# A change to a kernel

A Trainium2 kernel in Tile. Each change is traced through the code before it is run; then its result is given, and at the end why.

## The inputs

From the reference program:

~~~python
D_MODEL = 1024
BATCH = 1
SEQ = 1024
DEPTH = 1
N_META = 16
CHUNK = 128
META_PAD = (-N_META) % CHUNK
RET_HEADS = 8
RET_DK = 64
RET_DV = 128
RET_QK_W = RET_HEADS * RET_DK
RET_V_W = RET_HEADS * RET_DV
MLA_HEADS = 8
MLA_Q_RANK = 384
MLA_KV_RANK = 256
MLA_NOPE = 64
MLA_ROPE = 32
MLA_DV = 64
MLA_QK = MLA_NOPE + MLA_ROPE
D_FF = ((-(-8 * D_MODEL // 3) + 255) // 256) * 256
ROPE_BASE = 10000.0
RMS_EPS = 1e-6
GN_EPS = 1e-5
SPLIT_SIZES = (RET_QK_W, RET_QK_W, RET_V_W, RET_V_W, MLA_Q_RANK, MLA_KV_RANK, MLA_ROPE, D_MODEL, D_MODEL)
SPLIT_IDX = tuple(int(s) for s in np.cumsum(SPLIT_SIZES)[:-1])
D_IN = int(sum(SPLIT_SIZES))
kernel_name = "hybrid_retention_mla_gated_encoder"
_drawn_inputs = setup_inputs
def setup_inputs(seed: int = 0) -> dict:
    key = jax.random.key(seed)
    ks = jax.random.split(key, 24)
    f32 = jnp.float32
    def nrm(k, shape, fan_in):
        return jax.random.normal(k, shape, f32) * (fan_in ** -0.5)
    def gain(k, shape):
        return 1.0 + 0.02 * jax.random.normal(k, shape, f32)
    h_idx = jnp.arange(RET_HEADS, dtype=f32)
    gamma = 1.0 - 2.0 ** (-5.0 - h_idx)
    decay_base = jnp.log(-jnp.log(gamma))
    return {
        'x': jax.random.normal(ks[0], (BATCH, SEQ, D_MODEL), f32),
        'meta_tokens': jax.random.normal(ks[1], (N_META, D_MODEL), f32),
        'norm_mix_w': gain(ks[2], (DEPTH, D_MODEL)),
        'w_in': nrm(ks[3], (DEPTH, D_MODEL, D_IN), D_MODEL),
        'ret_decay_fwd': decay_base[None] + 0.05 * jax.random.normal(ks[4], (DEPTH, RET_HEADS), f32),
        'ret_decay_bwd': decay_base[None] + 0.05 * jax.random.normal(ks[5], (DEPTH, RET_HEADS), f32),
        'ret_gn_w': gain(ks[6], (DEPTH, RET_V_W)),
        'w_ret_out': nrm(ks[7], (DEPTH, RET_V_W, D_MODEL), RET_V_W),
        'mla_q_norm_w': gain(ks[8], (DEPTH, MLA_Q_RANK)),
        'w_uq': nrm(ks[9], (DEPTH, MLA_Q_RANK, MLA_HEADS * MLA_QK), MLA_Q_RANK),
        'mla_kv_norm_w': gain(ks[10], (DEPTH, MLA_KV_RANK)),
        'w_uk': nrm(ks[11], (DEPTH, MLA_KV_RANK, MLA_HEADS * MLA_NOPE), MLA_KV_RANK),
        'w_uv': nrm(ks[12], (DEPTH, MLA_KV_RANK, MLA_HEADS * MLA_DV), MLA_KV_RANK),
        'w_mla_out': nrm(ks[13], (DEPTH, MLA_HEADS * MLA_DV, D_MODEL), MLA_HEADS * MLA_DV),
        'w_o': nrm(ks[14], (DEPTH, D_MODEL, D_MODEL), D_MODEL),
        'norm_ffn_w': gain(ks[15], (DEPTH, D_MODEL)),
        'w_ffn_gate': nrm(ks[16], (DEPTH, D_MODEL, D_FF), D_MODEL),
        'w_ffn_up': nrm(ks[17], (DEPTH, D_MODEL, D_FF), D_MODEL),
        'w_ffn_down': nrm(ks[18], (DEPTH, D_FF, D_MODEL), D_FF),
        'norm_final_w': gain(ks[19], (D_MODEL,)),
    }
def setup_inputs(seed=0):
    import zlib
    import numpy as np
    out = dict(_drawn_inputs(seed))
    spreads = {}
    factors = {'norm_mix_w': 3.718,
     'ret_gn_w': 7.971,
     'mla_q_norm_w': 8.0,
     'mla_kv_norm_w': 8.0,
     'norm_ffn_w': 12.805,
     'norm_final_w': 8.057}
    for name, (base, spread) in spreads.items():
        noise = np.random.default_rng([zlib.crc32(name.encode()), seed]).standard_normal(out[name].shape)
        drawn = base * np.exp(spread * noise) if base else spread * noise
        out[name] = __import__('jax').numpy.asarray(drawn.astype(out[name].dtype))
    for name, factor in factors.items():
        out[name] = (out[name] * factor).astype(out[name].dtype)
    return out
~~~

## The kernel

This version passes the check below. Parts that the changes do not touch are left out, as marked.

~~~python
from contextlib import ExitStack
import numpy as np
import concourse.bass as bass
import concourse.tile as tile
from concourse import mybir
from concourse.masks import make_identity
F32 = mybir.dt.float32
F32R = mybir.dt.float32r
AF = mybir.ActivationFunctionType
ALU = mybir.AluOpType
AX = mybir.AxisListType
PSUM = bass.MemoryType.PSUM
DRAM = bass.MemoryType.DRAM
P = 128
NS, NT, NO = 3, 3, 2
D = 1024
S = 1024
NM = 16
L = S + NM
H = 8
KT = D // P
NB = S // P
# ... lines 23 to 25 left out
NAMES = ("11", "t2", "t3", "n1", "21", "t4", "22")
# ... lines 27 to 32 left out
C_MIX, C_FFN, C_FIN, C_GN, C_QN, C_KVN = 0, 8, 16, 24, 32, 35
NCOL = 37
def build(nc, tc, A, out):
# ... lines 36 to 38 left out
    def mk(pl, shape, tag, dt=F32):
        count[0] += 1
        name = f"{tag}_{count[0]}"
        n = int(np.prod(shape[1:]))
        if n % LINE == 0:
            return pl.tile(list(shape), dt, tag=tag, name=name)
        t = pl.tile([shape[0], -(-n // LINE) * LINE], dt, tag=tag, name=name)[:, :n]
        return t if len(shape) == 2 else t.rearrange("p (a b) -> p a b", b=shape[2])
    def fill(pl, n):
        pool.memset(mk(pl, (P, n), "fill"), 0.0)
    def sb(ctx, name, bufs=1, side=None, space=None):
        kw = {"reuse_waits": "tile"}
        if side:
            kw["side"] = side
        if space is not None:
            kw["space"] = space
            if space == DRAM:
                kw = {"space": space}
        return ctx.enter_context(tc.tile_pool(name=name, bufs=bufs, **kw))
    load = nc.sync.dma_start
    store = nc.sync.dma_start
    def f(t):
        return t.bitcast(F32)
    cp = sb(top, "const")
    dram = sb(top, "scratch", space=DRAM)
    warm = mk(cp, (P, 1), "warm")
    pool.memset(warm, 0.0)
    act.activation(warm, warm, AF.Exp)
    ident = mk(cp, (P, P), "ident")
    make_identity(nc, ident)
# ... lines 69 to 74 left out
    cols = mk(cp, (P, NCOL), "cols")
    load(cols, A["cols"])
    rstd = mk(cp, (P, NB + 1), "rstd")
    rst2 = mk(cp, (P, NB + 1), "rst2")
    sq_c = mk(cp, (P, NB + 1), "sq_c")
    skv_c = mk(cp, (P, NB + 1), "skv_c")
    z_d = mk(dram, (4, 8, P, 512), "z_d")
    r_d = mk(dram, (KT, P, S), "r_d")
    s_d = mk(dram, (KT, P, S), "s_d")
    g_d = mk(dram, (KT, P, S), "g_d")
    rg_d = mk(dram, (H, P, S), "rg_d")
    v_d = mk(dram, (H, P, S), "v_d")
# ... lines 87 to 92 stand in the diff
    f_d = mk(dram, (11, 7, P, 512), "f_d")
    def column(c):
        return cols[:, c : c + 1]
    def weights(pl, src, n, tag="w", rawpool=None):
        raw = mk(rawpool or pl, (P, n), tag + "r")
        load(raw, src)
        hi = mk(pl, (P, n), tag + "h", F32R)
        lo = mk(pl, (P, n), tag + "l", F32R)
        act.copy(hi, raw)
        dve.tensor_sub(lo, raw, f(hi))
        return hi, lo
    def mm3(ps, sh, sl, mh, ml, start, stop):
        pe.matmul(ps, sh, mh, start=start, stop=False)
        pe.matmul(ps, sh, ml, start=False, stop=False)
        pe.matmul(ps, sl, mh, start=False, stop=stop)
    def gemm(ps, w, xs, kt, lo, n):
        wh, wl = w
        for k in range(kt):
            ks = slice(k * P, (k + 1) * P)
            xh, xl = xs[k]
            mm3(ps, wh[:, ks], wl[:, ks], xh[:, lo : lo + n], xl[:, lo : lo + n], k == 0, k == kt - 1)
    def slot(pl, dt=F32):
        return mk(pl, (P, 512), "slot", dt)
    def split(t, ph, plo):
        hi, lo = slot(ph, F32R), slot(plo, F32R)
        act.copy(hi, t)
        dve.tensor_sub(lo, t, f(hi))
        return hi, lo
# ... lines 121 to 128 left out
    def spread(pspool, tag, dst, col, blocks, lo=0):
# ... lines 130 to 140 left out
    def seven(pools, srcs, blocks, meta=None):
# ... lines 142 to 151 left out
        side = {"11": a11, "t2": s2, "t3": a21, "n1": s1, "21": a12, "t4": a22, "22": s2}
        banks, w, begun = {}, {}, []
        def prod(b, qs=range(nq)):
            k = BANK[b]
            begins = k not in banks
            if begins:
                banks[k] = mk(pm_, (P, 512), "mm")
            ps = banks[k]
            if not len(qs):
                return ps
            if b not in w:
                if b == "22":
                    pool.tensor_sub(s2, s2, a12)
                hi, low = slot(wh_, F32R)[:, :n], slot(wl_, F32R)[:, :n]
                act.copy(hi, side[b])
                dve.tensor_sub(low, side[b], f(hi))
                w[b] = hi, low
            wh, wl = w[b]
            for q in qs:
                ks = slice(q * P, q * P + P)
                xh, xl = blocks[q][b]
                for i, (sw, sx) in enumerate(((wh, xh), (wh, xl), (wl, xh))):
                    pe.matmul(ps, sw[:, ks], sx, start=begins and q == qs[0] and i == 0,
                              stop=q == nq - 1 and i == 2, skip_group_check=True)
                if meta and b in meta[1]:
                    c, stat = meta[1][b]
                    for sw in (wh, wl):
                        pe.matmul(meta[0][:48, c : c + P], stat[q], sw[:, ks], start=not begun,
                                  stop=False, skip_group_check=True)
                        begun.append(1)
            return ps
        return prod
    def seven_out(prod, pl, post, rest=None):
        rest = rest or {}
        r = [rest.get(b, range(4)) for b in NAMES]
        e, v = slot(pl), slot(pl)
        act.copy(e, prod("11", r[0]))
        dve.tensor_add(e, prod("t2", r[1]), e)
        dve.tensor_add(v, prod("t3", r[2]), e)
        dve.tensor_sub(v, v, prod("n1", r[3]))
        post("22", v)
        post("11", prod("21"))
        t = slot(pl)
        dve.tensor_add(t, prod("t4"), e)
        post("21", t)
        dve.tensor_sub(e, e, prod("22"))
        post("12", e)
    def half(name):
        return slice(0, 512) if name[1] == "1" else slice(512, 1024)
    right, right2 = ExitStack(), ExitStack()
# ... lines 202 to 226 stand in the diff
        def win(i):
            return [A["w_in"][i, b] for b in range(4)]
        def side_copy(name, t):
            if name != "11":
                return t
            g = slot(cr)
            act.copy(g, t)
            return g
        def rg_post(j):
# ... lines 236 to 294 stand in the diff
        M1 = {"11": (0, ume), "21": (0, umo)}
        M2 = {"n1": (P, ume), "t4": (P, umx)}
        def meta_sum(ps, lo, n):
            t = slot(cr)[:NM, :n]
            act.copy(t, ps[32:48, lo : lo + n])
            dve.tensor_add(t, ps[0:NM, lo : lo + n], t)
            return t
# ... lines 302 to 317 stand in the diff
        def squares(c):
            for k in range(KT):
                t = slot(xl)
                load(t, A["xT"][k, :, c * 512 : c * 512 + 512])
                if k == 0:
                    act.square(ss[c], t)
                else:
                    act.square(t, t)
                    pool.tensor_add(ss[c], ss[c], t)
        def input_norm():
            t = slot(xl)[:, : KT * NM]
            load(t, A["xm"])
            act.square(t, t)
            dve.tensor_reduce(ssm, t.rearrange("p (k t) -> p t k", t=NM), axis=AX.X, op=ALU.add)
            ps = mk(pc, (P, 512), "mm")
# ... lines 333 to 335 left out
            def fin(n, bs):
                act.activation(rst2[:n, bs], ps[:n, bs], AF.Sqrt, bias=eps_c[:n], scale=1.0 / D)
# ... lines 338 to 340 left out
            spread(pc, "mm", rstd_b, rstd, list(range(NB + 1)))
            for c in range(2):
                for t in (cosf, sinf):
                    dve.tensor_mul(t[:, c * 512 : c * 512 + 512], t[:, c * 512 : c * 512 + 512], rstd_b[:, c * 512 : c * 512 + 512])
        def decays():
            idx = slot(xl)
            load(idx, A["idx"][:, : 4 * P])
            idc = mk(rt, (P, 3), "idc")
            load(idc, A["idx"][:, 4 * P :])
            load(dec, A["dec"].broadcast_to([P, 2 * H]))
            act.activation(dec, dec, AF.Exp)
# ... lines 352 to 366 stand in the diff
            act.activation(gch[0:64], dec[0:64, 0:H], AF.Exp, scale=float(P))
            act.activation(gch[64:128], dec[64:128, H : 2 * H], AF.Exp, scale=float(P))
        def project_v(j):
            ps = mk(pm, (P, 512), "mm")
            def post(name, t):
                g = side_copy(name, t)
# ... lines 373 to 379 stand in the diff
            t = meta_sum(ps, 0, 256)
            for h in range(2):
                store(vm_d[2 * j + h], t[:, h * P : h * P + P])
        def project_rope(j, key):
            def post(name, t):
                cs = half(name)
                sw = slot(sr)
                for a, b in ((0, 32), (32, 0), (64, 96), (96, 64)):
                    act.copy(sw[a : a + 32], t[b : b + 32])
                g = slot(cr) if name == "11" else t
                if key:
                    dve.scalar_tensor_tensor(g, t, 0.125, cosf[:, cs], ALU.mult, ALU.mult)
                    dve.scalar_tensor_tensor(sw, sw, 0.125, sinf[:, cs], ALU.mult, ALU.mult)
                else:
                    dve.tensor_mul(g, t, cosf[:, cs])
                    dve.tensor_mul(sw, sw, sinf[:, cs])
                pool.tensor_add(g, g, sw)
                if key:
                    pool.tensor_mul(g, g, rstd_b[:, cs])
                store(qk_d[int(key), 2 * j + int(name[0]) - 1, :, cs], g)
            ps = mk(pm, (P, 512), "mm") if key else None
            seven_out(seven(w7, win((10 if key else 8) + j), U, (ps, M1 | M2) if key else None), cr, post)
            if key:
                x = meta_sum(ps, 0, 256).rearrange("t (h c) -> t h c", c=64)
                y = slot(cr)[:NM, :256].rearrange("t (h c) -> t h c", c=64)
                def table(i, lo, n):
                    return tm[:, i : i + 1, lo : lo + n].broadcast_to([NM, 4, n])
                dve.tensor_mul(y[:, :, 0:32], x[:, :, 32:64], table(1, 0, 32))
                dve.tensor_mul(y[:, :, 32:64], x[:, :, 0:32], table(1, 32, 32))
                dve.tensor_mul(x, x, table(0, 0, 64))
# ... lines 410 to 422 stand in the diff
            project_rope(j, True)
        a1.close()
        cw = sb(cc, "core", 1)
        ay = sb(cc, "ay", 6)
        def core_pair(p):
            rq, rk = mk(cw, (P, S), "rq"), mk(cw, (P, S), "rk")
            load(rk, qk_d[1, p])
# ... lines 430 to 435 stand in the diff
                    pe.transpose(ps[:, c, :], rk[:, (4 * g + c) * P : (4 * g + c + 1) * P], ident)
                for h in range(2):
                    hh = 2 * p + h
                    src = ps[:, :, h * 64 : h * 64 + 64]
                    act.mul(kw[:, 4 * g : 4 * g + 4, h, 0:64], src, kwf[:, hh : hh + 1])
                    dve.tensor_scalar(kw[:, 4 * g : 4 * g + 4, h, 64:128], src, kwb[:, hh : hh + 1], None, ALU.mult)
# ... lines 442 to 458 stand in the diff
            act.copy(st[0:64, 0, :], u0[:64, :P])
            pool.memset(st[64:128, NB - 1, :], 0.0)
            ups = [mk(pc, (P, 512), "mm").rearrange("p (c i) -> p c i", i=P) for g in range(2)]
            for c in range(NB):
                pe.matmul(ups[c // 4][:, c % 4, :], kw[:, c, h, :], v[:, c, :], start=True, stop=True)
            g64f, g64b = gch[0:64, hh : hh + 1], gch[64:128, hh : hh + 1]
            for c in range(NB - 1):
                dve.scalar_tensor_tensor(
                    st[0:64, c + 1, :], st[0:64, c, :], g64f, ups[c // 4][0:64, c % 4, :], ALU.mult, ALU.add)
                b = NB - 1 - c
                dve.scalar_tensor_tensor(
                    st[64:128, b - 1, :], st[64:128, b, :], g64b, ups[b // 4][64:128, b % 4, :], ALU.mult, ALU.add)
            for g in range(2):
                cs = slice(g * 512, g * 512 + 512)
                sil = slot(ay)
                load(sil, rg_d[hh, :, cs])
                pool.tensor_mul(sil, sil, rstd_b[:, cs])
                act.activation(sil, sil, AF.Silu)
                sc = mk(pc, (P, 512), "mm").rearrange("p (c i) -> p c i", i=P)
                for c in range(4):
# ... lines 479 to 485 stand in the diff
                    pe.matmul(y[:, c, :], a[:, c, :], v[:, b, :], start=True, stop=False)
                    pe.matmul(y[:, c, :], qw[:, b, :], st[:, b, :], start=False, stop=True)
                bn = mk(cw, (P, 4, 6), "bn")
                mv = mk(cw, (P, 4, 2), "mv")
                sd = mk(cw, (P, 4), "sd")
                for c in range(4):
                    dve.bn_stats(bn[:, c, :], y[:, c, :])
                    dve.bn_aggr(mv[:, c, :], bn[:, c, :])
                act.activation(sd, mv[:, :, 1], AF.Sqrt, bias=gneps_c)
                dve.reciprocal(sd, sd)
                yn = slot(ay).rearrange("p (c i) -> p c i", i=P)
                for c in range(4):
                    dve.tensor_scalar(yn[:, c, :], y[:, c, :], mv[:, c, 0:1], sd[:, c : c + 1], ALU.subtract, ALU.mult)
                yt = mk(pc, (P, 512), "mm")
                for c in range(4):
                    pe.transpose(yt[:, c * P : c * P + P], yn[:, c, :], ident)
                dve.scalar_tensor_tensor(sil, yt, column(C_GN + hh), sil, ALU.mult, ALU.mult)
                store(z_d[p, (0, 7, 4, 6)[2 * h + g]], sil)
        def z_sums(p):
            n1, t3, t2, t4 = [slot(ay) for _ in range(4)]
            for t, i in ((n1, 0), (t3, 7), (t2, 6), (t4, 4)):
                load(t, z_d[p, i])
            pool.tensor_sub(n1, n1, t3)
            pool.tensor_sub(t3, t2, t3)
            pool.tensor_add(t2, t2, n1)
            pool.tensor_sub(t4, t4, t2)
            for t, i in ((n1, 3), (t3, 2), (t2, 1), (t4, 5)):
                store(z_d[p, i], t)
        def gate_post(dst, m0):
            def post(name, t):
                cs = half(name)
                g = slot(cr) if name == "11" else t
                (dve if name == "11" else pool).tensor_mul(g, t, rstd_b[:, cs])
# ... lines 519 to 556 stand in the diff
            def fin(n, bs):
                dve.scalar_tensor_tensor(col[:n, bs], ps[:n, bs], 1.0 / (nk * P), rst2[:n, bs], ALU.mult, ALU.mult)
                act.activation(col[:n, bs], col[:n, bs], AF.Sqrt, bias=eps_c[:n])
                dve.reciprocal(col[:n, bs], col[:n, bs])
                dve.scalar_tensor_tensor(col[:n, bs], col[:n, bs], post, rstd[:n, bs], ALU.mult, ALU.mult)
# ... lines 562 to 571 stand in the diff
            dve.tensor_mul(sb_[32:48], ks[0:16], sa[0:16])
            dve.tensor_sub(ca[0:16], ca[0:16], sb_[0:16])
            dve.tensor_add(ca[32:48], ca[32:48], sb_[32:48])
            act.copy(kh, ca)
            dve.tensor_sub(ca, ca, f(kh))
# ... lines 577 to 618 stand in the diff
        wa = sb(right, "wa", 1, side="right")
        spread(pc, "mm", skv_b, skv_c, list(range(NB + 1)))
        qr_d = [[mk(dram, (P, S), f"qr{i}{j}") for j in range(2)] for i in range(2)]
        wx = []
        for i in range(2):
            raw = slot(wr1)[:, :384]
            load(raw, A["w_uq"][4 + i])
            hi, low = slot(wh1, F32R)[:, :384], slot(wl1, F32R)[:, :384]
            act.copy(hi, raw)
            dve.tensor_sub(low, raw, f(hi))
            wx.append((hi, low))
        for lo, n in RCH:
            c = slice(lo, lo + n)
            cm, sm = slot(cr), slot(cr)
            load(cm, A["cM"][:, c])
            load(sm, A["sM"][:, c])
            xx = []
            for i in range(2):
                ps = mk(pm, (P, 512), "mm")
                gemm(ps, wx[i], cq, 3, lo, n)
                xx.append(ps)
            for i in range(2):
# ... lines 641 to 644 left out
                hi = slot(cr, F32R)
# ... lines 646 to 649 left out
        def ret_post(j):
            def post(name, t):
                m, cs = 2 * j + int(name[0]) - 1, half(name)
                g = slot(cr)
                load(g, g_d[m, :, cs])
                dve.tensor_mul(g, t, g)
                store(r_d[m, :, cs], g)
# ... lines 657 to 659 left out
    with ExitStack() as c1:
# ... lines 661 to 667 left out
        w2 = sb(c1, "att2", 2)
        w4 = sb(c1, "att4", 4)
        qk_t = {}
        def heads_begin(p):
            wq = weights(wa, A["w_uq"][p], 384, "q")
            wk = weights(wa, A["w_uk"][p], 256, "k")
            for h in range(2):
                hh = 2 * p + h
# ... lines 676 to 684 left out
        def heads_k(p, wk, lo, n):
# ... lines 686 to 688 left out
            for h in range(2):
                k = qk_t[2 * p + h][1]
                hs = slice(64 * h, 64 * h + 64)
# ... lines 692 to 695 left out
        def heads_q(p, wq, lo, n):
# ... lines 697 to 699 left out
            for h in range(2):
                q = qk_t[2 * p + h][0]
                hs = slice(64 * h, 64 * h + 64)
# ... lines 703 to 709 left out
        def softmax(hh, qb, s, sums):
# ... lines 711 to 713 left out
            nm = mk(w4, (P, 1), "nm")
# ... lines 715 to 740 left out
        def inverse(hh, qc, sums):
# ... lines 742 to 748 left out
            lb = mk(w4, (64, 256), "lb")
            load(lb, l_d[hh, 2 * qc : 2 * qc + 2].rearrange("b i -> (b i)").unsqueeze(0).broadcast_to([64, 256]))
            return lb
        def mix_values(hh, qc, pt, lb):
# ... lines 753 to 761 left out
            hs = slice((hh % 2) * 64, (hh % 2) * 64 + 64)
# ... lines 763 to 769 left out
        for lo, n in ACH:
            heads_k(0, w0[1], lo, n)
        for lo, n in QCH:
# ... lines 773 to 775 left out
        def soft(unit, s):
            hh, qc = unit
# ... lines 778 to 781 left out
        with ExitStack() as c2:
            wv = sb(c2, "wv", 1)
            wuv = weights(wv, A["w_uv"], D, "v")
            for b in range(NB + 1):
# ... lines 786 to 788 left out
                for k in range(2):
                    ks = slice(k * 512, (k + 1) * 512)
# ... lines 791 to 796 left out
        ptp = sb(c1, "pt", 2)
        wnext, late, o_s = None, None, []
        def mix(what):
            if what:
                hh, qc, pt = what
                mix_values(hh, qc, pt, lb_t[hh, qc])
        for i, (hh, qc) in enumerate(units):
            nxt = units[i + 1] if i + 1 < len(units) else None
            pt = [mk(ptp, (P, NB + 1 - j, 256), t, F32R) for j, t in enumerate(("pth", "ptl"))]
# ... lines 806 to 824 left out
            if (hh, qc) in O_AT:
                g = O_AT.index((hh, qc))
                raw = slot(wr3)
# ... lines 828 to 841 left out
    with ExitStack() as c1:
# ... lines 843 to 850 left out
        pm = sb(c1, "ps_mm3", 7, space=PSUM)
# ... lines 852 to 854 left out
        def pieces(src, n):
            w = []
            for lo in range(0, n, 512):
                c = min(512, n - lo)
                raw = slot(wr3)
                load(raw[:, :c], src[:, lo : lo + c])
                hi, low = slot(wh3, F32R), slot(wl3, F32R)
# ... lines 862 to 865 left out
        def gemm_p(ps, w, xs, kt, c, cols=slice(0, 512)):
            for k in range(kt):
                wh, wl = w[k // 4]
                ks = slice((k % 4) * P, (k % 4) * P + P)
                xh, xl = xs[k][c]
                mm3(ps, wh[:, ks], wl[:, ks], xh[:, cols], xl[:, cols], k == 0, k == kt - 1)
        o = [o_s[2 * k : 2 * k + 2] for k in range(3)]
        o.append([split(o3[c], bt, bt) for c in range(2)])
# ... lines 874 to 890 left out
        def norm(c, cols, extra=None):
# ... lines 892 to 905 left out
        for c in range(2):
            for m in range(KT):
# ... lines 908 to 917 left out
                if c == 0:
                    h0[m] = hm
                    hi, lw = slot(bt, F32R), slot(bt, F32R)
# ... lines 921 to 923 left out
                elif m % 2 == 0:
                    g12, n1 = slot(xr), slot(xr)
# ... lines 926 to 928 left out
                else:
                    g22, t2 = slot(xr), slot(xr)
# ... lines 931 to 945 left out
        w7 = (wr3, ws3, wh3, wl3, pm)
        for j in range(11):
            sil = {}
            def gate_post(name, t):
                cs = slice(0, 512) if name[1] == "1" else slice(512, 1024)
                if name == "11":
                    g = slot(xr)
                    dve.tensor_mul(g, t, rs2_b[:, cs])
                else:
                    g = t
                    pool.tensor_mul(g, g, rs2_b[:, cs])
                act.activation(g, g, AF.Silu)
                pool.tensor_mul(g, g, rs2_b[:, cs])
                sil[name] = g
# ... lines 960 to 987 left out
        w7 = (wr3, ws3, wh3, wl3, pm)
# ... lines 989 to 1039 left out
        for m, lo, n in [(m, *e) for e in ((0, 512), (512, 256), (768, 256)) for m in range(KT)]:
# ... lines 1041 to 1078 left out
    rq, rk, rv, rg, wcq, wckv, wkr, wg1, wg2 = np.split(w_in, cut, axis=1)
# ... lines 1080 to 1132 left out
~~~

## The check

Each version is built for the chip and then run in the instruction-level simulator with its race detector on. The run must end, and the outputs must be finite and agree with the reference within bounds. A version can fail by a data race, a semaphore race, a deadlock, NaN or inf, wrong values, a read of memory that it has not written, or a refusal by the build. The simulator fills memory that was never written with NaN and refuses most reads of bytes that still belong to an earlier tile. Tile gives a tile its slot at its first write; tiles of one tag take their slots in the order in which the code first writes them, while other ready work may be reordered; a deadlock over slots is found when the kernel is built.

## Change 1, to the kernel above

~~~diff
--- before.py
+++ after.py
@@ -87,6 +87,9 @@
     vm_d = mk(dram, (H, NM, P), "vm_d")
     km_d = mk(dram, (2, NM, 256), "km_d")
     qk_d = mk(dram, (2, 4, P, S), "qk_d")
+    t_d = mk(dram, (16, P, P), "t_d")
+    cq_d = mk(dram, (3, 2, P, S), "cq_d")
+    ckv_d = mk(dram, (2, 2, P, L), "ckv_d")
     o_d = mk(dram, (4, P, S), "o_d")
     l_d = mk(dram, (H, NB, P), "l_d")
     h_d = mk(dram, (KT, 2, P, 512), "h_d")
@@ -202,25 +205,33 @@
     edge = sb(top, "edge", side="right").tile([P, 8], F32, tag="edge", name="edge")
     pool.memset(edge, 0.0)
     with ExitStack() as c1:
-        bt1 = sb(c1, "tokens", 4)
+        rfill = sb(right, "rfill", 1, side="right")
+        fill(rfill, 32)
+        mid = ExitStack()
+        bta = sb(mid, "tokens_a", 4, side="right")
+        mp = sb(mid, "misc", 1, side="right")
+        btb = sb(c1, "tokens_b", 4)
         wr1, ws1 = sb(c1, "w1r", 5), sb(c1, "w1s", 2)
         wh1, wl1 = sb(c1, "w1h", 3), sb(c1, "w1l", 3)
         cr = sb(c1, "c1", 6)
         pm = sb(c1, "ps_mm", 5, space=PSUM)
         pc = sb(c1, "ps_core", 3, space=PSUM)
         w7 = (wr1, ws1, wh1, wl1, pm)
-        mid = ExitStack()
-        mp = sb(mid, "misc")
         rstd_b = mk(mp, (P, L), "rstd_b")
+        lss = mk(mp, (P, L), "lss")
         um = mk(mp, (P, KT, 48), "um", F32R)
         umd = mk(mp, (P, 4, 48), "umd", F32R)
+        places = [bta]
+        def block(nm):
+            pl = places[0] if nm in ("11", "t2") else btb
+            return [mk(pl, (P, 512), t + nm, F32R) for t in "hl"]
         def bsplit(nm, t):
-            hi, lo = mk(bt1, (P, 512), "h" + nm, F32R), mk(bt1, (P, 512), "l" + nm, F32R)
+            hi, lo = block(nm)
             act.copy(hi, t)
             dve.tensor_sub(lo, t, f(hi))
             return hi, lo
         def bscale(nm, t, col):
-            hi, lo = mk(bt1, (P, 512), "h" + nm, F32R), mk(bt1, (P, 512), "l" + nm, F32R)
+            hi, lo = block(nm)
             act.mul(hi, t, col)
             dve.scalar_tensor_tensor(lo, t, col, f(hi), ALU.mult, ALU.subtract)
             return hi, lo
@@ -236,59 +247,89 @@
             def post(name, t):
                 store(rg_d[2 * j + int(name[0]) - 1, :, half(name)], side_copy(name, t))
             return post
+        def rest_out(group, pl):
+            for prod, e, post in group:
+                dve.tensor_add(e, prod("t2"), e)
+            vs = [slot(pl) for _ in group]
+            for (prod, e, post), v in zip(group, vs):
+                dve.tensor_add(v, prod("t3"), e)
+            for (prod, e, post), v in zip(group, vs):
+                dve.tensor_sub(v, v, prod("n1"))
+                post("22", v)
+            for prod, e, post in group:
+                t = slot(pl)
+                dve.tensor_add(t, prod("t4"), e)
+                post("21", t)
+            for prod, e, post in group:
+                dve.tensor_sub(e, e, prod("22"))
+                post("12", e)
         U = [{} for _ in range(4)]
+        hold = sb(c1, "hold", 3)
         with ExitStack() as c2:
-            xp, hold = sb(c2, "x", 7), sb(c2, "hold", 8)
-            wf = sb(c2, "wfirst", 8)
+            xp, wf = sb(c2, "x", 15), sb(c2, "wfirst", 6)
             def xload(k, c):
                 t = slot(xp)
                 load(t, A["xT"][k, :, c * 512 : c * 512 + 512])
                 return t
-            kept = []
+            def col(k):
+                return column(C_MIX + k)
+            def wfirst(src, ph, plo):
+                raw = slot(wr1)
+                load(raw, src)
+                return split(raw, ph, plo)
+            def products(ps, w, b, q, begins):
+                ks = slice(q * P, q * P + P)
+                for i, (sw, sx) in enumerate(((w[0], U[q][b][0]), (w[0], U[q][b][1]), (w[1], U[q][b][0]))):
+                    pe.matmul(ps, sw[:, ks], sx, start=begins and i == 0, stop=q == 3 and i == 2, skip_group_check=True)
+            banks = [mk(pm, (P, 512), "mm") for _ in range(4)]
+            x11, x21, wa11, es = [], [], [], []
+            for i in range(4):
+                x11.append(xload(2 * i, 0))
+                wa11.append(wfirst(win(i)[0], wf if i < 3 else wh1, wf if i < 3 else wl1))
+                U[i]["11"] = bscale("11", x11[i], col(2 * i))
+                for q in range(i):
+                    products(banks[i], wa11[i], "11", q, q == 0)
+                for j in range(i + 1):
+                    products(banks[j], wa11[j], "11", i, i == 0)
+            for i in range(4):
+                es.append(slot(hold if i < 3 else cr))
+                act.copy(es[i], banks[i])
+                x21.append(xload(2 * i + 1, 0))
+                U[i]["21"] = bscale("21", x21[i], col(2 * i + 1))
+            for i in range(4):
+                w = wfirst(win(i)[3], wh1, wl1)
+                for q in range(4):
+                    products(banks[i], w, "21", q, False)
+                rg_post(i)("11", banks[i])
+            xm = slot(cr)[:, : KT * NM].rearrange("p (k t) -> p k t", t=NM)
+            load(xm, A["xm"].rearrange("p (k t) -> p k t", t=NM))
+            dve.tensor_mul(xm, xm, cols[:, C_MIX : C_MIX + KT].unsqueeze(2).broadcast_to([P, KT, NM]))
+            xd = slot(cr)[:, : 4 * NM].rearrange("p (k t) -> p k t", t=NM)
+            x4 = xm.rearrange("p (q a) t -> p q a t", a=2)
+            dve.tensor_sub(xd, x4[:, :, 1, :], x4[:, :, 0, :])
+            for dst, src in ((um, xm), (umd, xd)):
+                pool.memset(f(dst), 0.0)
+                act.copy(dst[:, :, 0:NM], src)
+                dve.tensor_sub(dst[:, :, 32:48], src, f(dst)[:, :, 0:NM])
+            x12, x22, t4 = [], [], []
             for q in range(4):
-                w1, w2 = column(C_MIX + 2 * q), column(C_MIX + 2 * q + 1)
-                x11 = xload(2 * q, 0)
-                if q == 0:
-                    pa = seven((wr1, ws1, wf, wf, pm), win(0), U)
-                x12, x22 = xload(2 * q, 1), xload(2 * q + 1, 1)
-                if q == 0:
-                    pb = seven((wr1, ws1, wh1, wl1, pc), win(1), U)
-                g12, n1, g22, t2 = slot(cr), slot(cr), slot(hold), slot(hold)
-                U[q]["11"] = bscale("11", x11, w1)
-                act.mul(g12, x12, w1)
-                dve.scalar_tensor_tensor(n1, x11, w1, g12, ALU.mult, ALU.subtract)
-                act.mul(g22, x22, w2)
-                pool.tensor_add(t2, g22, n1)
+                x12.append(xload(2 * q, 1))
+                x22.append(xload(2 * q + 1, 1))
+                act.mul(x12[q], x12[q], col(2 * q))
+                dve.scalar_tensor_tensor(x11[q], x11[q], col(2 * q), x12[q], ALU.mult, ALU.subtract)
+                act.mul(x22[q], x22[q], col(2 * q + 1))
+                t2 = slot(cr)
+                dve.tensor_add(t2, x22[q], x11[q])
                 U[q]["t2"] = bsplit("t2", t2)
-                pool.tensor_sub(g12, g22, g12)
-                U[q]["t3"] = bsplit("t3", g12)
-                U[q]["n1"] = bsplit("n1", n1)
-                for b in NAMES[:3]:
-                    pa(b, [q])
-                    pb(b, [q])
-                pa("n1", [q])
-                kept.append((g22, t2))
-            x21 = [xload(2 * q + 1, 0) for q in range(4)]
+                dve.scalar_tensor_tensor(x21[q], x21[q], col(2 * q + 1), t2, ALU.mult, ALU.subtract)
             for q in range(4):
-                U[q]["21"] = bscale("21", x21[q], column(C_MIX + 2 * q + 1))
-            for q in range(4):
-                g22, t2 = kept[q]
-                dve.scalar_tensor_tensor(t2, x21[q], column(C_MIX + 2 * q + 1), t2, ALU.mult, ALU.subtract)
-                U[q]["t4"] = bsplit("t4", t2)
-            for q in range(4):
-                U[q]["22"] = bsplit("22", kept[q][0])
-            seven_out(pa, cr, rg_post(0), {b: () for b in NAMES[:4]})
-            seven_out(pb, cr, rg_post(1), {b: () for b in NAMES[:3]})
-        xm = slot(cr)[:, : KT * NM].rearrange("p (k t) -> p k t", t=NM)
-        load(xm, A["xm"].rearrange("p (k t) -> p k t", t=NM))
-        dve.tensor_mul(xm, xm, cols[:, C_MIX : C_MIX + KT].unsqueeze(2).broadcast_to([P, KT, NM]))
-        xd = slot(cr)[:, : 4 * NM].rearrange("p (k t) -> p k t", t=NM)
-        x4 = xm.rearrange("p (q a) t -> p q a t", a=2)
-        dve.tensor_sub(xd, x4[:, :, 1, :], x4[:, :, 0, :])
-        for dst, src in ((um, xm), (umd, xd)):
-            pool.memset(f(dst), 0.0)
-            act.copy(dst[:, :, 0:NM], src)
-            dve.tensor_sub(dst[:, :, 32:48], src, f(dst)[:, :, 0:NM])
+                dve.tensor_sub(x12[q], x22[q], x12[q])
+                U[q]["t3"] = bsplit("t3", x12[q])
+            for nm, t in (("n1", x11), ("t4", x21), ("22", x22)):
+                for q in range(4):
+                    U[q][nm] = bsplit(nm, t[q])
+            rest_out([(seven(w7, win(0), U), es[0], rg_post(0)),
+                      (seven((wr1, ws1, wh1, wl1, pc), win(1), U), es[1], rg_post(1))], cr)
         ume = [um[:, 2 * q, :] for q in range(4)]
         umo = [um[:, 2 * q + 1, :] for q in range(4)]
         umx = [umd[:, q, :] for q in range(4)]
@@ -302,16 +343,13 @@
         cc, a1 = ExitStack(), ExitStack()
         tb = sb(cc, "tables")
         dec = mk(tb, (P, 2 * H), "dec")
-        dmat = [mk(tb, (P, P), f"dmat{h}") for h in range(H)]
-        tf = [mk(tb, (P, P), f"tf{p}") for p in range(4)]
-        tbk = [mk(tb, (P, P), f"tbk{p}") for p in range(4)]
         kwf, kwb, kwm, gch = [mk(tb, (P, H), t) for t in ("kwf", "kwb", "kwm", "gch")]
         rt = sb(a1, "rope")
         cosf, sinf = mk(rt, (P, S), "cosf"), mk(rt, (P, S), "sinf")
         tm = mk(rt, (NM, 2, 64), "tm")
         ss = [mk(rt, (P, 512), f"ss{c}") for c in range(2)]
         ssm = mk(rt, (P, NM), "ssm")
-        xl, sr, ve = sb(a1, "xl", 4), sb(a1, "swap", 3), sb(a1, "ve", 4)
+        xl, sr = sb(a1, "xl", 6), sb(a1, "swap", 3)
         load(cosf, A["cR"])
         load(sinf, A["sR"])
         load(tm, A["tR"].rearrange("t (a c) -> t a c", a=2))
@@ -352,15 +390,23 @@
             dve.tensor_scalar(dec, dec, -1.0, None, ALU.mult)
             ip, im = idx[:, 0:P], idx[:, P : 2 * P]
             rowf, rowb = idx[:, 2 * P : 3 * P], idx[:, 3 * P : 4 * P]
+            dts = [slot(xl) for _ in range(2)]
             for h in range(H):
                 lf, lb = dec[:, h : h + 1], dec[:, H + h : H + h + 1]
-                t = dmat[h]
+                t = dts[h // 4][:, (h % 4) * P : (h % 4) * P + P]
                 dve.tensor_scalar(t, ip, lf, None, ALU.mult)
                 dve.scalar_tensor_tensor(t, im, lb, t, ALU.mult, ALU.add)
                 act.activation(t, t, AF.Exp)
+                store(t_d[h], t)
+            tts = [slot(xl), slot(sr)]
+            for h in range(H):
                 hs = slice((h % 2) * 64, (h % 2) * 64 + 64)
-                act.activation(tf[h // 2][hs], rowf[hs], AF.Exp, scale=lf[hs])
-                act.activation(tbk[h // 2][hs], rowb[hs], AF.Exp, scale=lb[hs])
+                for t, row, o in ((tts[0], rowf, 0), (tts[1], rowb, H)):
+                    c = slice((h // 2) * P, (h // 2) * P + P)
+                    act.activation(t[hs, c], row[hs], AF.Exp, scale=dec[hs, o + h : o + h + 1])
+            for p in range(4):
+                for i in range(2):
+                    store(t_d[8 + 4 * i + p], tts[i][:, p * P : p * P + P])
             for t, i, o, n in ((kwf, 0, 0, P), (kwb, 1, H, P), (kwm, 2, 0, NM)):
                 dve.tensor_scalar(t[:n], dec[:n, o : o + H], idc[:n, i : i + 1], None, ALU.mult)
                 act.activation(t[:n], t[:n], AF.Exp)
@@ -373,7 +419,7 @@
                 pt = mk(pc, (P, 512), "mm")
                 for i in range(4):
                     pe.transpose(pt[:, i * P : i * P + P], g[:, i * P : i * P + P], ident)
-                vv = slot(ve)
+                vv = slot(cr)
                 act.copy(vv, pt)
                 store(v_d[2 * j + int(name[0]) - 1, :, half(name)], vv)
             seven_out(seven(w7, win(4 + j), U, (ps, M1 | M2)), cr, post)
@@ -410,13 +456,12 @@
                 dve.tensor_add(x, x, y)
                 dve.tensor_scalar(x, x, rst2[:NM, NB : NB + 1], 0.125, ALU.mult, ALU.mult)
                 store(km_d[j], x.rearrange("t h c -> t (h c)"))
+        rest_out([(seven(w7, win(2), U), es[2], rg_post(2))], cr)
+        squares(0)
+        rest_out([(seven(w7, win(3), U), es[3], rg_post(3))], cr)
+        squares(1)
         project_v(0)
-        squares(0)
-        project_v(1)
-        squares(1)
-        project_v(2)
         input_norm()
-        project_v(3)
         decays()
         for j in range(2):
             project_rope(j, False)
@@ -430,6 +475,9 @@
             load(rq, qk_d[0, p])
             kw = mk(cw, (P, NB, 2, P), "kw")
             km = mk(cw, (NM, 2, 64), "km")
+            tf, tbk = mk(cw, (P, P), "tf"), mk(cw, (P, P), "tbk")
+            load(tf, t_d[8 + p])
+            load(tbk, t_d[12 + p])
             for g in range(2):
                 ps = mk(pc, (P, 512), "mm").rearrange("p (c i) -> p c i", i=P)
                 for c in range(4):
@@ -442,17 +490,19 @@
             load(km, km_d[p // 2, :, (p % 2) * P : (p % 2) * P + P].rearrange("t (h c) -> t h c", c=64))
             for h in range(2):
                 act.mul(km[:, h, :], km[:, h, :], kwm[:NM, 2 * p + h : 2 * p + h + 1])
-            return rq, rk, kw, km
-        def core(p, h, rq, rk, kw, km):
+            return rq, rk, kw, km, tf, tbk
+        def core(p, h, rq, rk, kw, km, tf, tbk):
             hh = 2 * p + h
+            dmat = mk(cw, (P, P), "dmat")
+            load(dmat, t_d[hh])
             hs = slice(h * 64, h * 64 + 64)
             v, vm = mk(cw, (P, NB, P), "v"), mk(cw, (NM, P), "vm")
             load(v, v_d[hh].rearrange("p (c e) -> p c e", e=P))
             load(vm, vm_d[hh])
             qw = mk(cw, (P, NB, P), "qw")
             rq3 = rq[hs].rearrange("p (c i) -> p c i", i=P)
-            pool.tensor_mul(qw[0:64], rq3, tf[p][hs].unsqueeze(1).broadcast_to([64, NB, P]))
-            pool.tensor_mul(qw[64:128], rq3, tbk[p][hs].unsqueeze(1).broadcast_to([64, NB, P]))
+            pool.tensor_mul(qw[0:64], rq3, tf[hs].unsqueeze(1).broadcast_to([64, NB, P]))
+            pool.tensor_mul(qw[64:128], rq3, tbk[hs].unsqueeze(1).broadcast_to([64, NB, P]))
             st = mk(cw, (P, NB, P), "st")
             u0 = mk(pc, (P, 512), "mm")
             pe.matmul(u0[:64, :P], km[:, h, :], vm, start=True, stop=True)
@@ -479,7 +529,7 @@
                     t = slice((4 * g + c) * P, (4 * g + c + 1) * P)
                     pe.matmul(sc[:, c, :], rk[hs, t], rq[hs, t], start=True, stop=True)
                 a = slot(ay).rearrange("p (c i) -> p c i", i=P)
-                dve.tensor_mul(a, sc, dmat[hh].unsqueeze(1).broadcast_to([P, 4, P]))
+                dve.tensor_mul(a, sc, dmat.unsqueeze(1).broadcast_to([P, 4, P]))
                 y = mk(pc, (P, 512), "mm").rearrange("p (c i) -> p c i", i=P)
                 for c in range(4):
                     b = 4 * g + c
@@ -519,38 +569,21 @@
                 act.activation(g, g, AF.Sigmoid)
                 store(dst[m0 + int(name[0]) - 1, :, cs], g)
             return post
-        fillers = [(2, rg_post(2)), (3, rg_post(3))]
-        fillers += [(12 + i, gate_post(g_d if i < 4 else s_d, 2 * (i % 4))) for i in range(8)]
-        def filler():
-            if fillers:
-                i, post = fillers.pop(0)
-                seven_out(seven(w7, win(i), U), cr, post)
-        for p in range(4):
-            t = core_pair(p)
-            for h in range(2):
-                core(p, h, *t)
-                filler()
-            z_sums(p)
-        while fillers:
-            filler()
-        cc.close()
-        ap = sb(right, "latent", 1, side="right")
-        cq = [(mk(ap, (P, S), f"cqh{k}", F32R), mk(ap, (P, S), f"cql{k}", F32R)) for k in range(3)]
-        ckv = [tuple(mk(ap, (P, 1152), f"ck{j}{k}", F32R)[:, :L] for j in "hl") for k in range(2)]
         kr_d = [mk(dram, (48, L), f"kr{j}") for j in range(2)]
-        lp = sb(mid, "lat")
-        lsl = sb(mid, "lat2", 2)
-        lss = mk(lp, (P, L), "lss")
-        def latent_part(t, c, hi, low, col, first):
-            act.mul(hi[:, c], t, col)
-            dve.scalar_tensor_tensor(low[:, c], t, col, f(hi)[:, c], ALU.mult, ALU.subtract)
+        def latent_part(t, c, dst, col, first):
+            n = c.stop - c.start
+            hi = slot(cr, F32R)[:, :n]
+            act.mul(hi, t, col)
             if first:
                 act.square(lss[:, c], t)
             else:
-                n = c.stop - c.start
                 q = slot(cr)[:, :n]
                 act.square(q, t)
                 pool.tensor_add(lss[:, c], lss[:, c], q)
+            lo = slot(cr)[:, :n]
+            dve.scalar_tensor_tensor(lo, t, col, f(hi), ALU.mult, ALU.subtract)
+            store(dst[0][:, c], f(hi))
+            store(dst[1][:, c], lo)
         def latent_norm(col, nk, post, blocks):
             ps = mk(pc, (P, 512), "mm")
             token_sums(ps, lss, 0, blocks)
@@ -562,10 +595,10 @@
             both(fin, blocks)
         def shared_key(ks, c):
             n = c.stop - c.start
-            ca, sa = slot(lsl)[:48, :n], slot(lsl)[:48, :n]
+            ca, sa = slot(ay)[:48, :n], slot(ay)[:48, :n]
             load(ca, A["cM"][:48, c])
             load(sa, A["sM"][:48, c])
-            sb_, kh = slot(cr)[:48, :n], slot(cr, F32R)[:48, :n]
+            sb_, kh = slot(ay)[:48, :n], slot(ay, F32R)[:48, :n]
             dve.tensor_mul(ks, ks, rstd_b[:48, c])
             dve.tensor_mul(ca, ks, ca)
             dve.tensor_mul(sb_[0:16], ks[32:48], sa[32:48])
@@ -577,42 +610,71 @@
             store(kr_d[0][:, c], f(kh))
             store(kr_d[1][:, c], ca)
         tail = slice(S, L)
-        ps = mk(pm, (P, 512), "mm")
-        def kv_post(name, t):
-            k = int(name[0]) - 1
-            latent_part(t, half(name), *ckv[k], column(C_KVN + k), name in ("11", "22"))
-        seven_out(seven(w7, win(20), U, (ps, M1 | M2)), cr, kv_post)
-        t = meta_sum(ps, 0, 256)
-        pt = mk(pc, (P, 512), "mm")
-        for k in range(2):
-            pe.transpose(pt[:, k * NM : k * NM + NM], t[:, k * P : k * P + P], ident[:NM, :NM])
-            latent_part(pt[:, k * NM : k * NM + NM], tail, *ckv[k], column(C_KVN + k), k == 0)
-        latent_norm(skv_c, 2, 1.0, range(NB + 1))
-        def q_post(name, t):
-            k = int(name[0]) - 1
-            latent_part(t, half(name), *cq[k], column(C_QN + k), name in ("11", "22"))
-        seven_out(seven(w7, win(21), U), cr, q_post)
-        ps = mk(pm, (P, 512), "mm")
-        def qr_post(name, t):
-            if name[0] == "1":
-                latent_part(t, half(name), *cq[2], column(C_QN + 2), False)
-            else:
-                shared_key(t[:48], half(name))
-        seven_out(seven(w7, win(22), U, (ps, M2)), cr, qr_post)
-        t = meta_sum(ps, P, 48)
-        pt = mk(pc, (P, 512), "mm")
-        pe.transpose(pt[:48, :NM], t, ident[:NM, :NM])
-        ks = slot(cr)[:48, :NM]
-        act.copy(ks, pt[:48, :NM])
-        shared_key(ks, tail)
-        latent_norm(sq_c, 3, 96.0**-0.5, range(NB))
-        mid.close()
+        def project_kv():
+            ps = mk(pm, (P, 512), "mm")
+            def post(name, t):
+                k = int(name[0]) - 1
+                latent_part(t, half(name), ckv_d[k], column(C_KVN + k), name in ("11", "22"))
+            seven_out(seven(w7, win(20), U, (ps, M1 | M2)), cr, post)
+            t = meta_sum(ps, 0, 256)
+            pt = mk(pc, (P, 512), "mm")
+            for k in range(2):
+                pe.transpose(pt[:, k * NM : k * NM + NM], t[:, k * P : k * P + P], ident[:NM, :NM])
+                latent_part(pt[:, k * NM : k * NM + NM], tail, ckv_d[k], column(C_KVN + k), k == 0)
+            latent_norm(skv_c, 2, 1.0, range(NB + 1))
+        def project_q():
+            def post(name, t):
+                k = int(name[0]) - 1
+                latent_part(t, half(name), cq_d[k], column(C_QN + k), name in ("11", "22"))
+            seven_out(seven(w7, win(21), U), cr, post)
+        def project_key():
+            ps = mk(pm, (P, 512), "mm")
+            def post(name, t):
+                if name[0] == "1":
+                    latent_part(t, half(name), cq_d[2], column(C_QN + 2), False)
+                else:
+                    shared_key(t[:48], half(name))
+            seven_out(seven(w7, win(22), U, (ps, M2)), cr, post)
+            t = meta_sum(ps, P, 48)
+            pt = mk(pc, (P, 512), "mm")
+            pe.transpose(pt[:48, :NM], t, ident[:NM, :NM])
+            ks = slot(cr)[:48, :NM]
+            act.copy(ks, pt[:48, :NM])
+            shared_key(ks, tail)
+            latent_norm(sq_c, 3, 96.0**-0.5, range(NB))
+        def project_gates(i):
+            seven_out(seven(w7, win(12 + i), U), cr, gate_post(g_d if i < 4 else s_d, 2 * (i % 4)))
+        fillers = [lambda p=p: project_v(p) for p in (1, 2, 3)] + [project_kv, project_q, project_key]
+        fillers += [lambda i=i: project_gates(i) for i in range(8)]
+        for p in range(4):
+            t = core_pair(p)
+            for h in range(2):
+                core(p, h, *t)
+                fillers.pop(0)()
+            z_sums(p)
+        while len(fillers) > 2:
+            fillers.pop(0)()
+        cc.close()
+        places[0] = sb(c1, "z_a", 4)
         Z = [{} for _ in range(4)]
-        for i, nm in enumerate(NAMES):
+        def z_split(nm):
             for q in range(4):
                 raw = slot(cr)
-                load(raw, z_d[q, i])
+                load(raw, z_d[q, NAMES.index(nm)])
                 Z[q][nm] = bsplit(nm, raw)
+        z_split("11")
+        fillers.pop(0)()
+        z_split("t2")
+        fillers.pop(0)()
+        for nm in NAMES[2:]:
+            z_split(nm)
+        mid.close()
+        ap = sb(right, "latent", 1, side="right")
+        cq = [(mk(ap, (P, S), f"cqh{k}", F32R), mk(ap, (P, S), f"cql{k}", F32R)) for k in range(3)]
+        ckv = [tuple(mk(ap, (P, 1152), f"ck{j}{k}", F32R)[:, :L] for j in "hl") for k in range(2)]
+        for dst, src in [(t, cq_d[k][j]) for k in range(3) for j, t in enumerate(cq[k])] + [
+                (t, ckv_d[k][j]) for k in range(2) for j, t in enumerate(ckv[k])]:
+            load(f(dst), src)
         swp = sb(right, "skv", 1, side="right")
         skv_b = mk(swp, (P, L), "skv_b")
         fill(swp, 112)
~~~

### Trace

1. The hunks in order.
- Hunk 1: new DRAM scratch `t_d` (16,P,P), `cq_d` (3,2,P,S), `ckv_d` (2,2,P,L), all F32.
- Hunk 2: token blocks split over `bta` (right side, tags h11, l11, ht2, lt2) and `btb`; `mp` moves right; `lss` moves into `mp`; `block()` picks the pool through `places[0]`.
- Hunk 3: `rest_out`; `hold` with 3 bufs in `c1`; `xp` 15, `wf` 6; four `banks` of `pm`, tag "mm"; the "11" and "21" products of groups 0 to 3 made by hand; in-place work on x tiles.
- Hunk 4: `dmat`, `tf`, `tbk` leave `tb`; `xl` 6; pool `ve` removed.
- Hunk 5: `decays` writes into `xl`/`sr` slots and stores to `t_d`.
- Hunk 6: `vv` comes from `cr`.
- Hunk 7: `rest_out` for groups 2, 3; only `project_v(0)` stays early.
- Hunks 8 to 10: `tf`, `tbk`, `dmat` loaded from `t_d` into `cw`.
- Hunk 11: `latent_part` stores hi and lo to DRAM; old fillers removed.
- Hunk 12: `shared_key` takes four `ay` slots.
- Hunk 13: projections become fillers; pool `z_a`; `load(f(dst), src)` into F32R tiles `cq`, `ckv`.

2. Hand-made products. Trip i=0: `products(banks[0], wa11[0], "11", 0, True)` starts bank 0. Trip i=1: q=0 on bank 1 with `q == 0` true starts it, then j=0,1 add q=1 with begins false. Trip i=3: q=0..2 on bank 3, then q=3 on banks 0..3. Each bank gets q=0..3 once, started once. `act.copy(es[i], banks[i])` saves the "11" product, then "21" accumulates with begins false. The Trainium skill, PSUM page, states that the last-matmul flag has no effect on the bits and that a synchronised read in mid-group is allowed. `post("11", prod("21"))` in `seven_out` implies "21" shares the bank of "11". `BANK` is left out. Weight index `win(i)[3]` for "21": `side` maps "21" to `a12`, and the order of `srcs` is in lines 142 to 151, which are not printed.

3. Token algebra. `x12[q]` = g12; `x11[q]` = x11·w1 − g12 = n1; `x22[q]` = g22; t2 = g22 + n1; `x21[q]` = x21·w2 − t2 = t4; `x12[q]` = g22 − g12 = t3. Each equals the removed lines term by term. `rest_out` repeats `seven_out` without the "11" and "21" products.

4. Slots of `xp` (15). x11 ×4, x21 ×4, then x12/x22 pairs: `x22[3]` is tile 16 and needs one tile freed. Last readers: `x12[0]` is read last by `bsplit("t3", x12[0])`, after `dve.tensor_sub(x12[0], x22[0], x12[0])`. That line follows, in code, the q=3 trip, whose `dve.tensor_add(t2, x22[3], x11[3])` needs tile 16. Does this cycle? `tensor_sub` on `x12[0]` depends only on q=0 data, and the scheduler may move ready work. Its outputs ht3[0], lt3[0] are first of their tags in `btb`, so a slot is free. Order of first writes in tag "slot" of `xp` is unaffected, as the sub is not a first write. `x12[0]` frees, `x22[3]` loads; the cycle opens only through reordering, which Tile permits.

5. Slots of `cr` (6) in the opening. `es[3]` holds one until `rest_out` of group 3. `side_copy("11")`, `xm`, `xd`, `t2` are short-lived. First `rest_out`: es[3], two `vs`, then two `t`: v is stored by `post("22")`, at most 5 live. `wh1` (3): `wa11[3]` hi frees after its products, which need only U[0..3]["11"]. `wf`: 3 pairs, 6 slots. `pm` (5): four banks are released after `rg_post(i)("11", ...)`, all before group 0's new banks are written.

6. `decays`. `xl` (6): `idx`, two `dts`, `tts[0]`: 4 live. `t_d[h]` h=0..7 written fully, `t_d[8+4i+p]` gives 8..11 forward and 12..15 backward; `load(tf, t_d[8 + p])`, `load(tbk, t_d[12 + p])` match. `tts` columns (h//2)·128, partitions by h%2, fill all 128×512. `scale=dec[hs, o+h]` equals the old `lf[hs]`, `lb[hs]`.

7. Filler order against `v_d`. `core(p,h)` reads `v_d[2p+h]`, written by `project_v(p)`. Sequence: core(0,0), v1, core(0,1), v2, core(1,0), v3, core(1,1), kv, core(2,0), q, core(2,1), key, core(3,0), gate 0, core(3,1), gate 1. Every `project_v(p)` precedes pair p. 14 fillers, 8 popped, 4 by the `while`, 2 after `cc.close()`. The last two are gates, which use `cr`, `pm`, `rstd_b` and U, not the closed `ay`. `project_key` uses `ay`, `rst2`, `tm`-free code, inside `cc`. `project_v` touches no pool of `a1` on the printed lines now that `ve` is gone; lines are complete for it.

8. `lss`. Posts come 22, 11, 21, 12. "22" first writes 512:1024, "11" first writes 0:512, and the tail k=0 is first. `project_q` overwrites after `latent_norm` of kv read it, ordered by Tile. `project_key` adds with first false onto q's sums. Coverage of `ckv_d`: both halves for k=0,1 and tail 1024:1040; `cq_d[2]` by names 11 and 12.

9. `cr` in `latent_part`. During post "21": e, t, hi, q, lo = 5 of 6; v of "22" was read out already. `es[3]` is gone by then. In `project_v(0)`: e, v or t, g, vv = 4. `shared_key` takes 4 of 6 `ay` slots. In the tail of kv: `t`, hi, q, lo. No overflow.

10. Z blocks. `z_split("11")` and "t2" go to the new `z_a`, so they do not wait on U while gates 6 and 7 still read it. `z_split("t3")` onward take `btb` slots after the last filler is traced. `raw` tiles of those hold `cr` slots until U frees, but they are first written after the last filler's `cr` tiles in tag order. No cycle. `z_a` costs 4 tags × 4 × 2 KiB = 32 KiB, opened after `cc` closed; the full SBUF total cannot be formed from the printed lines.

11. `load(f(dst), src)`. Source F32, destination viewed as F32, so no cast on the sync queue. The Trainium skill, DMA page, states a float32r destination always casts and needs GpSimd; the bitcast avoids that. The tiles are still F32R and feed `gemm(ps, wx[i], cq, ...)` directly. `low` now arrives unrounded F32, where before DVE wrote it as F32R; the numeric difference is second order. Whether a build check objects to an F32R matmul operand written by DMA, the Trainium skill does not say. `kr_d[1]` already stores an F32 residual `ca`; its reader is left out.

12. Pool order. `mid` (right side) closes before `ap` opens on the right; `c2` closes before `tb` on the left; `hold` and `z_a` stay in `c1`. Stack order holds on each side.

13. Weighing. No certain fault shows on the printed lines. Possible ones, in order met: space or the F32R loads refused at build; the 15-slot `xp`, closed by `bsplit("t3", x12[0])` depending on q=0 alone; the unseen weight index. The riskiest new access is `load(f(dst), src)`, closed for casting by `f(dst)`. The forecast is a pass.

Verdict before the run: it passes the check (chance of passing: 62 in 100).

### Result

The version was refused by the build.

~~~text
ValueError: Not enough space for pool "wfirst" with 12 kb per partition, max_allocated=0 in MemoryType.SB. There was 10.125 kb per partition left
  Pool allocated at kernel.py:57
  line 1191, in kernel: build(nc, tc, aps, out)
  line 1128, in build: top.close()
~~~

## Trying a fix

Step 10 left the total open. The message gives 10.125 KiB left for "wfirst", which asks six 2 KiB slots, 12 KiB. `wh1` and `wl1` have room for `wa11[2]`, so four slots suffice.

The same slip follows at "ay". Without `hold` (6) and `xp` (30) there are 46.125 KiB; "tables" takes likely 0.3125, "core" 30.75, "ay" 12. With `hold` kept in `c1`, about 43.1 exceeds 40.125. `hold` is dead after `a1`, so it goes on the right above `mp` and closes there.

Slots run short too. The paired `rest_out` orders group 1's "t2" weight in `wh1` before group 0's "t3" and "n1". Likely `s1`, `s2` fill the two `ws1` slots, group 1 waits for group 0's `s1`, and that waits behind group 1's weight. Two calls in turn end that cycle.

~~~diff
--- before.py
+++ after.py
@@ -265,7 +265,8 @@
                 post("12", e)
         U = [{} for _ in range(4)]
-        hold = sb(c1, "hold", 3)
+        held = ExitStack()
+        hold = sb(held, "hold", 3, side="right")
         with ExitStack() as c2:
-            xp, wf = sb(c2, "x", 15), sb(c2, "wfirst", 6)
+            xp, wf = sb(c2, "x", 15), sb(c2, "wfirst", 4)
             def xload(k, c):
                 t = slot(xp)
@@ -286,5 +287,5 @@
             for i in range(4):
                 x11.append(xload(2 * i, 0))
-                wa11.append(wfirst(win(i)[0], wf if i < 3 else wh1, wf if i < 3 else wl1))
+                wa11.append(wfirst(win(i)[0], wf if i < 2 else wh1, wf if i < 2 else wl1))
                 U[i]["11"] = bscale("11", x11[i], col(2 * i))
                 for q in range(i):
@@ -329,6 +330,6 @@
                 for q in range(4):
                     U[q][nm] = bsplit(nm, t[q])
-            rest_out([(seven(w7, win(0), U), es[0], rg_post(0)),
-                      (seven((wr1, ws1, wh1, wl1, pc), win(1), U), es[1], rg_post(1))], cr)
+            rest_out([(seven(w7, win(0), U), es[0], rg_post(0))], cr)
+            rest_out([(seven((wr1, ws1, wh1, wl1, pc), win(1), U), es[1], rg_post(1))], cr)
         ume = [um[:, 2 * q, :] for q in range(4)]
         umo = [um[:, 2 * q + 1, :] for q in range(4)]
@@ -468,4 +469,5 @@
             project_rope(j, True)
         a1.close()
+        held.close()
         cw = sb(cc, "core", 1)
         ay = sb(cc, "ay", 6)
~~~

"wfirst" now takes 8 of 10.125 KiB, and "ay" leaves about 3.1 KiB after `hold` closes. `z_a`, "latent", "skv" and "wa" also fit by count, with about 2.5 KiB spare. `wh1` holds `wa11[2]`, `wa11[3]` and one "21" weight; both first ones free without any "21" product. The open risks are the sixteenth x tile, the F32R loads and pools on lines left out. A pass is somewhat likelier than not. Chance of passing: 64 in 100.

The patched version passed the check.

The run confirms that the patched version builds and passes; it was not run on a chip. The patch cures the shortage and keeps the x tiles, the DRAM spills and the fillers. It gives up the pairing of groups 0 and 1 in `rest_out`. That split rests on a guess about `s1` and `s2` in left-out lines, so its need is not proven. The move of `hold` rests on the count of about 43.1 KiB against 40.125. Neither was tested alone.

## Why change 1 failed

A pool is placed only if all its bufs fit in one partition beside every pool then open. The rule comes from the build's message; the Trainium skill, SBUF page, gives about 208 KiB usable. Before the change, "x", "hold" and "wfirst" had 7, 8 and 8 slots, 46 KiB, and `lss` was opened only later. The change made them 48 KiB and put `lss`, 4160 bytes, into `mp`.

On a chip. The build refuses this version, so no program exists and nothing reaches a chip.

The trace in hindsight. No step summed SBUF for the opening phase. Step 5 counted the `wf` slots for deadlock only, and step 10 turned to space only at `z_a`. For the opening phase nearly every pool is printed with bufs and shape: 186 KiB up to `xp`, about 10.4 for `mp` and 12 for `wf` make about 208.4 before `cp` and padding, against about 208 usable. Step 13's "No certain fault shows on the printed lines" does not hold against that sum. It listed space with no number and ranked `load(f(dst), src)` as riskiest.

The patched version leaves that line and the 15 slots of `xp` as they were and passes, so step 4's reordering holds there. Step 12 checked the stack order with `hold` in `c1` but not the space. By the count above, "ay" would not have fitted there. That placement was never built that far, because the build stopped at "wfirst" and the patched version moves `hold` to the right side.

To carry over. When a change resizes pools or moves a tile into a pool that opens earlier, add tags × bufs × bytes per partition for all pools open at that point, old against new, and compare with about 208 KiB; a lower bound above the limit already decides it. Repeat the sum at each later point where pools open, since a pool kept open longer counts there too.
